# Transformer block with stick-breaking attention, causal convolution and product-key expert lookup

A Trainium2 kernel in raw Bass, and a series of changes to it. Each change is traced through the code, then its result is given.

The kernel runs eight blocks of 128 rows in five fronts; `timetable` spreads each front's steps over 1024 ticks, one tick per expert pick. For pick `t` GpSimd gathers a u row and a v row into two neighbouring cells of the 14-cell `ring`, VectorE dots u with `h2r`, ScalarE applies Gelu and builds `wmask`, and TensorE mixes v into `acc` pair by pair. The gather waits on `dots_done` and `pair_done` before it reuses cells, and `dot` waits on one of eight `uv_in` semaphores. TensorE also runs the projections, transposes and key scores of the fronts, with weights streamed by the sync engine and results passed through PSUM under counting semaphores. `rank` steps on VectorE turn each quarter's key scores into the 32 picks of that quarter.

## The inputs

The reference program's inputs, by name, type and shape:

~~~text
x: float32 [1, 1024, 1024]
norm1_g: float32 [1, 1024]
w_in: float32 [1, 1024, 3072]
q_norm_g: float32 [1, 64]
k_norm_g: float32 [1, 64]
conv_w: float32 [1, 3, 512]
sb_out_g: float32 [1, 512]
conv_out_g: float32 [1, 512]
w_out: float32 [1, 1024, 1024]
norm2_g: float32 [1, 1024]
peer_w_q: float32 [1, 1024, 2048]
peer_sub_keys: float32 [1, 2, 128, 128]
peer_u: float32 [1, 16384, 1024]
peer_v: float32 [1, 16384, 1024]
~~~

## The kernel

This version passes the check below. Parts that the changes do not touch are left out, as marked.

~~~python
from contextlib import ExitStack
import concourse.bass as bass
from concourse import mybir
F32 = mybir.dt.float32
U32 = mybir.dt.uint32
I32 = mybir.dt.int32
ALU = mybir.AluOpType
ACT = mybir.ActivationFunctionType
AX_X = mybir.AxisListType.X
P = 128
D = 1024
S = 1024
BLOCKS = S // P
KD = D // P
HEADS = 8
DH = 64
DSB = HEADS * DH
CH = DSB // P
SCALE = DH ** -0.5
PH = 8
TOPK = 16
NKEYS = 128
PICKS = PH * TOPK
HALF = P // 2
PAIRS = PICKS // 2
QUARTERS = 4
QPICKS = PICKS // QUARTERS
SLOTS = 8
U_HOLD, V_HOLD = 5, SLOTS
TURN = U_HOLD + V_HOLD
CELLS = TURN + 1
W_SLOTS = 3
X_SLOTS = 3
H_SLOTS = 2
G_SLOTS = 4
S_SLOTS = 7
MIX_LAG = 3
PIECES = 48
HELD = 11
EARLY = 32
SPARE = 5
TURN_OVER = SPARE + W_SLOTS
X_AT = (28, 30)
SPARE_END = 4 * TURN_OVER - W_SLOTS
FIRST_HELD = PIECES - HELD
FIRST_ROOM = FIRST_HELD - 6
LOAD_FROM = 8
WARM = 22
EPS = 1e-6
MASKED = -1e30
TAKEN = -3e38
MAGIC = float(0x5F3759DF)
SUPER = (1, 1, 2, 2, 2)
FIRST = [sum(SUPER[:f]) for f in range(len(SUPER))]
WHEN = [(-1, -1, 10), (8, 66, 84), (72, 224, 262), (262, 470, 514), (521, 732, 775)]
RANK_TIME = [0, 2, 4, 7, 9, 11, 14, 15, 17, 20, 25]
RANK_LEAD = 34
STORE_LATER, LOAD_LATER = 6, 10
X_LATE = 4
H2_AT = {3: 266, 5: 518, 7: 790}
PIECE_K, PIECE_V, PIECE_CONV, PIECE_OUT, PIECE_PEER = 4, 8, 12, 24, 32
EARLY_PICKS, FIRST_GATES, FIRST_PICKS = PIECE_PEER + 5, PIECE_PEER + 8, PIECE_PEER + 10
SOON = TOPK // 2
C_G1, C_CONV, C_GCV, C_GSB, C_GQ, C_GK, C_G2, C_END = 0, 8, 20, 24, 28, 29, 30, 38
def super_of(b):
    return max(f for f in range(len(SUPER)) if FIRST[f] <= b)
def heads_at_once(b):
    return max(1, min(HEADS, S // (P * (b + 1)) // 2 * 2))
def passes(b):
    return HEADS // heads_at_once(b)
PASS0 = [sum(passes(b) for b in range(b0)) for b0 in range(BLOCKS + 1)]
def cell(t):
    return U_HOLD * (t % TURN) % TURN
def home(f, j):
    if j >= FIRST_HELD:
        return "held", j - FIRST_HELD
    if f == 0:
        return ("early", j % CELLS) if j < EARLY else ("stream", 0)
    if f == 1 and j < SPARE_END and j % TURN_OVER < SPARE:
        return "spare", j % TURN_OVER
    if j >= FIRST_ROOM:
        kind, room = divmod(j - FIRST_ROOM, 3)
        if f <= room + 1:
            return ("vals", "keys")[kind], room + 1
    return "stream", 0
STREAM = [(f, j) for f in range(len(SUPER)) for j in range(PIECES) if home(f, j)[0] == "stream"]
PLACED = ([(0, j) for j in range(FIRST_HELD, PIECES)] + [(1, j) for j in range(SPARE)]
          + [(1, j) for j in range(FIRST_ROOM, FIRST_HELD)])
def piece_at(n, j):
    if n == 2 and PIECE_OUT <= j < PIECE_PEER:
        return PIECE_OUT + (0, 1, 4, 5, 2, 3, 6, 7)[j - PIECE_OUT]
    return j
def front_steps(f):
    n, blocks = SUPER[f], range(FIRST[f], FIRST[f] + SUPER[f])
    piece = (2.8, 2.0)[n - 1] * n
    def w(*pieces):
        if n == 1:
            return [(piece, ("w", j)) for j in pieces]
        return [(piece / 2, (half, j)) for j in pieces for half in ("v", "w")]
    def pause(ticks):
        return 0.0, ("pause", ticks)
    main = [(1.0, ("norm", blocks[0]))]
    for b in blocks[1:]:
        main += [pause(X_LATE if b >= X_SLOTS + 2 else 0), (1.0, ("norm", b))]
    main += [pause(1), (6.0, ("root1", blocks[0])), pause(6)]
    main += [(2.0, ("h_scale", b)) for b in blocks] + [pause(2)]
    main += [(3.0, ("h", b)) for b in blocks] + [(3.0, ("hT", b)) for b in blocks] + [pause(4)]
    main += w(*range(PIECE_V)) + [(1.0, ("qk_square", b)) for b in blocks] + w(8)
    main += [(6.0, ("qk_root", blocks[0]))] + w(9, 10) + [(3.0, ("qk_scale", b)) for b in blocks] + w(11)
    conv = []
    for c in range(CH):
        j = PIECE_CONV + 3 * c
        if n == 2 and c == 0:
            conv += w(j, j + 1) + [(3.0, ("qk_turn", blocks[0]))] + w(j + 2)
            conv += [(2.0 * n, ("conv", c)), (3.0, ("qk_turn", blocks[1]))]
        else:
            conv += w(*range(j, j + 3)) + [(2.0 * n, ("conv", c))]
    turns = [(b, p) for b in blocks for p in range(passes(b))]
    if n == 1:
        main += [pause(2), (3.0, ("qk_turn", blocks[0]))]
        attend = []
        for b, p in turns:
            attend += [(4.0, ("scores", b, p)), (6.0, ("stick", b, p)), (3.0, ("turn", b, p)),
                       (2.0, ("values", b, p))]
        attend += [(2.0, ("sb_turn", blocks[0])), (1.0, ("sb_sum", blocks[0])), (4.0, ("root2", blocks[0]))]
        main += conv[:3] + attend[:1] + conv[3:5] + attend[1:2] + conv[5:] + attend[2:3] + [(2.0, ("conv_sum",))]
# ... lines 127 to 129 left out
        main += w(24) if f == 0 else []
        for step, j in zip(rest[-a:], range(25 if f == 0 else 24, 28)):
            main += [step] + w(j)
        main += rest[len(rest) - a + (4 if f else 3):]
        main += [(1.5, ("add", 1, 0)), (1.5, ("add", 1, 1))]
        main += w(*range(28, 32)) + [(1.5, ("add", 0, 0)), (1.5, ("add", 0, 1))]
    else:
        main += conv[:-3] + [(4.0, ("scores", *turns[0]))] + conv[-3:]
        for s in range(len(turns) + 3):
            if s >= 3:
                b, p = turns[s - 3]
                main += [(2.0, ("values", b, p))]
            if 2 <= s < len(turns) + 2:
                main += [(3.0, ("turn", *turns[s - 2]))]
            if s >= 3 and p == passes(b) - 1:
                main += [(2.0, ("sb_turn", b))]
            if 0 < s < len(turns):
                main += [(4.0, ("scores", *turns[s]))]
            if 1 <= s < len(turns) + 1:
                main += [(6.0, ("stick", *turns[s - 1]))]
# ... lines 150 to 154 left out
        for half in range(2):
            for part in (1, 0):
                j = 24 + 4 * half + 2 * (1 - part)
                main += w(j, j + 1) + [(1.5 * n, ("add", part, half))]
    main += [pause(2 if n == 2 else 0)] + [(4.0, ("x_turn", b)) for b in blocks]
    main += [(2.0 if n == 2 else 0.0, ("g2", blocks[0]))] if f else []
    main += [(1.0, ("h2_square", b)) for b in blocks]
    main += [(4.0, ("h2_root", blocks[0])), (2.0, ("h2", blocks[0]))]
    main += [(0.0, ("h2_copy", blocks[0]))] if f else []
    lag, peers = (1 if f == 0 else 2), []
    for j in range(PIECES - PIECE_PEER + lag):
        if j < PIECES - PIECE_PEER:
            peers += w(PIECE_PEER + j)
        if f == 0 and j % 4 == 0 and j:
            peers.insert(len(peers) - 1, (0.5, ("part", j - lag)))
            peers.insert(len(peers) - 1, (1.0, ("key_scores", j // 4 - 1)))
        elif f == 0 and j == 2:
            peers.insert(len(peers) - 1, (0.5, ("part", j - lag)))
            peers.insert(len(peers) - 1, (0.0, ("key_scores_half",)))
        elif j >= lag:
            peers += [(0.5, ("part", j - lag))]
            if (j - lag) % 4 == 3:
                peers += [(1.0, ("key_scores", (j - lag) // 4))]
    if f:
        split = 1 + max(k for k, (_, step) in enumerate(peers) if step == ("key_scores", 0))
        return main + peers[:split], peers[split:]
    place = {step: 1 + k for k, (_, step) in enumerate(peers)}
    head, e, g, z = (place[step] for step in (("key_scores", 0), ("w", EARLY_PICKS), ("w", FIRST_GATES), ("w", FIRST_PICKS)))
    once = [(1.0, (name, *part)) for name, *part in (
        ("first_rank", 0), ("first_rank", 1), ("first_turn",), ("later_rank",), ("later_sums",), ("gate", 0, 0), ("later_look",),
        ("turn_picks", 0, 0))]
    return (main + peers[:head] + [(0.0, ("h2_copy", 0))] + once[:2] + peers[head:e] + once[2:5] + peers[e:g] + once[5:6]
            + peers[g:z] + once[6:]), peers[z:]
def rank_steps(b, q):
    names = [("rank", 0), ("rank", 1), ("rank", 2), ("combine", 0), ("combine", 1), ("combine", 2), ("gate",),
             ("look_up", 0), ("look_up", 1), ("look_up", 2), ("turn_picks",)]
    return [(1.0, (name, b, q, *part)) for name, *part in names]
VECTOR_RANK = {"rank": 1.9, "combine": 1.9, "look_up": 1.8}
VECTOR_SPARE = 1.2
def vector_load(out):
    busy, over = {}, 0.0
    for tick in range(BLOCKS * PICKS):
        for f, name, *args in out.get(tick, ()):
            n = SUPER[f]
            if name == "stick":
                over += 3.6 * heads_at_once(args[0]) * P * (args[0] + 1) / S
            over += {"root1": 2.4, "hT": 1.4, "qk_root": 2.4 + 1.3 * n, "qk_scale": 1.3, "conv": 1.3 + 0.7 * n, "sb_turn": 0.7,
                     "root2": 2.4, "add": 0.8 * n, "x_turn": 1.4, "h2_root": 2.4, "h2": 2.6}.get(name, 0.0)
        busy[tick] = over
        over = max(0.0, over - VECTOR_SPARE)
    return busy
def timetable():
    out = {}
    for f in range(len(SUPER)):
        a, middle, z = WHEN[f]
        for steps, lo, hi in zip(front_steps(f), (a, middle), (middle, z)):
            pauses = sum(step[1] for _, step in steps if step[0] == "pause") if hi > lo else 0
            total, so_far, paused = sum(length for length, _ in steps), 0.0, 0
            for length, step in steps:
                if step[0] == "pause":
                    paused += step[1] if hi > lo else 0
                    continue
                out.setdefault(lo + paused + int((hi - lo - pauses) * so_far / total), []).append((f, *step))
                so_far += length
    for b, tick in H2_AT.items():
        out.setdefault(tick, []).extend([(super_of(b), name, b) for name in ("g2", "h2", "h2_copy")])
    busy = vector_load(out)
    for r in range(1, BLOCKS * QUARTERS):
        before = -2
        b, q = divmod(r, QUARTERS)
        for (_, step), k in zip(rank_steps(b, q), RANK_TIME):
            start = QPICKS * r - RANK_LEAD
            tick = start + k if start >= 0 else -1 + k * (QPICKS * r - 10) // RANK_TIME[-1]
            if step[0] in VECTOR_RANK and start >= 0:
                soon = max(before + 1, tick)
                tick = min(range(soon, soon + 4), key=lambda at: (round(busy.get(at, 0.0), 1), at))
                busy[tick] = busy.get(tick, 0.0) + VECTOR_RANK[step[0]]
            before = tick = max(before, tick)
            out.setdefault(tick, []).append((super_of(b), *step))
    return out
STEPS = timetable()
TICKS = BLOCKS * PICKS
END = TICKS + 2 + MIX_LAG
def scored(b, q):
    f = super_of(b)
    return 4 * FIRST[f] + q * SUPER[f] + (b - FIRST[f]) + 1
def nth(b, q):
    return QUARTERS * b + q + 1
def score_slot(b, q):
    return 3 + q if b % 2 else q % 3
def score_slot_before(b, q):
    if b % 2:
        return nth(b - 2, q) if b > 1 else 0
    if q == 3:
        return nth(b, 0)
    return nth(b - 2, 3 if q == 0 else q) if b else 0
def build(nc, x, wstream, chan, keys, table, out):
    with ExitStack() as ctx:
        def sb(name, shape, dt=F32):
            return ctx.enter_context(nc.sbuf_tensor(name, shape, dt))
        def ps(name, shape):
            return ctx.enter_context(nc.psum_tensor(name, shape, F32))
        def sem(name):
            return ctx.enter_context(nc.semaphore(name))
        ring = sb("ring", [P, CELLS, D])
        w_ring = sb("w_ring", [P, W_SLOTS, 1024])
        w_held = sb("w_held", [P, HELD, 1024])
        kT = sb("kT", [P, CH, S])
        vals_sb = sb("vals_sb", [P, BLOCKS, DSB])
        xs = sb("xs", [P, X_SLOTS, D])
        h2r = sb("h2r", [P, H_SLOTS, 2, D])
        hT = sb("hT", [P, KD, 2 * P])
        rb = sb("rb", [P, S])
        rc = sb("rc", [P, S])
        rd = sb("rd", [P, S])
        qT = sb("qT", [P, 2, CH, P])
        cvT = sb("cvT", [P, CH, 2 * P])
        carry = sb("carry", [P, CH, 2])
        idx_t = sb("idx_t", [P, QUARTERS, 2, TOPK], U32)
        gate_t = sb("gate_t", [P, QUARTERS, 2, TOPK])
        scores = sb("scores", [P, S_SLOTS, 512])
        gmask = sb("gmask", [P, G_SLOTS, HALF])
        wmask = sb("wmask", [P, SLOTS, HALF])
        stack = sb("stack", [P, HALF])
        ident = sb("ident", [P, P])
# ... lines 280 to 305 left out
        invh = sb("invh", [P, 2])
        dots = sb("dots", [P, SLOTS])
        sb_sq = scores[:, 1, :]
        squares = rd
        pq = rd
        turned_over = hT[:].rearrange("p k t -> p (k t)")
        spare = (turned_over[:, 0:S], turned_over[:, S:2 * S])
        acc = ps("acc", [P, D])
# ... lines 314 to 328 left out
        w_in = [sem(f"w_in{i}") for i in range(W_SLOTS)]
        early_in = [sem(f"early_in{i}") for i in range(CELLS)]
        held_in = sem("held_in")
        spare_in = [sem(f"spare_in{i}") for i in range(SPARE)]
# ... lines 333 to 381 left out
        h2_copied = sem("h2_copied")
        uv_in = [sem(f"uv_in{i}") for i in range(SLOTS)]
        dots_done = sem("dots_done")
        gmask_ready = sem("gmask_ready")
        gelu_done = sem("gelu_done")
        wmask_ready = sem("wmask_ready")
        pair_done = sem("pair_done")
        acc_free = sem("acc_free")
        x_free = sem("x_free")
# ... lines 391 to 395 left out
        def wait(eng, s, value):
            if value > 0:
                eng.wait_ge(s, value)
        def grid(ap, n):
            return ap.rearrange("p (a b) -> p a b", a=n)
        def spread(ap, n):
            return ap.unsqueeze(2).to_broadcast([ap.shape[0], ap.shape[1], n])
        def heads_of(b, p):
            m, n = heads_at_once(b), P * (b + 1)
            return [(h, 0 if m == 1 else (h % 2) * 512 + (h % m) // 2 * n) for h in range(p * m, (p + 1) * m)]
        def weights(f, j):
# ... lines 407 to 415 left out
            if kind == "spare":
                return (xs[:, 2, :], h2r[:, 1, 0, :], h2r[:, 1, 1, :],
                    scores[:, 3:5, :].rearrange("p s d -> p (s d)"), scores[:, 5:7, :].rearrange("p s d -> p (s d)"))[at]
            return w_ring[:, STREAM.index((f, j)) % W_SLOTS, :]
        def conv_banks(n, c):
            return (po[:], bank_a, bank_b) if n == 2 and c % 2 == 0 else (po[:], bank_c, bank_d)
        def conv_room(n):
            flat = (qT[:, 1, :, :].rearrange("p c t -> p (c t)"), scores[:, 1:3, :].rearrange("p s d -> p (s d)"))[n - 1]
            wide = n * P
            return flat[:, 0:wide], flat[:, wide:2 * wide], flat[:, 2 * wide:3 * wide + 2]
        def sticks(b, p):
            f = super_of(b)
            return (rb, rc) if SUPER[f] == 1 or (PASS0[b] + p - PASS0[FIRST[f]]) % 2 == 0 else spare
        def span(ap, b):
            m, n = heads_at_once(b), P * (b + 1)
            return ap[:, 0:n] if m == 1 else grid(ap[:], 2)[:, :, 0:m // 2 * n]
        def by_head(ap, b, lo, hi):
            m, n = heads_at_once(b), P * (b + 1)
            if m == 1:
                return ap[:, lo:n + hi]
            return grid(ap[:], 2)[:, :, 0:m // 2 * n].rearrange("p k (a n) -> p k a n", n=n)[:, :, :, lo:n + hi]
        def raw(i):
            return (rd[:], cvT[:].rearrange("p c t -> p (c t)"))[i]
        def place(t):
            b, q, r, i = t // PICKS, t % PICKS // QPICKS, t % QPICKS // 2, t % 2
            return b, q, i, r
        def staged(b):
            return rb if b % 2 else h2r[:, 0, 0, :]
        def g2_place(b):
            return pz if b else acc
        def finish_tick(b):
            return PICKS * (b + 1) + 1
        block = ctx.enter_context(nc.Block())
        @block.sync
        def _(sp):
            def source(f, j):
                here = wstream[piece_at(SUPER[f], j)]
                return here.rearrange("p (c d) -> p c d", c=CH) if home(f, j)[0] == "keys" else here
            def piece(m):
                if m >= W_SLOTS:
                    f, j = STREAM[m - W_SLOTS]
                    sp.wait_ge(piece_done, f * PIECES + j + 1)
                f, j = STREAM[m]
                sp.dma_start(weights(f, j), source(f, j)).then_inc(w_in[m % W_SLOTS], 16)
            def early_piece(j):
                wait(sp, piece_done, j - CELLS + 1)
                sp.dma_start(weights(0, j), source(0, j)).then_inc(early_in[j % CELLS], 16)
            def placed_piece(f, j):
                kind, at = home(f, j)
                landed = spare_in[at] if kind == "spare" else {"held": held_in, "vals": room_in, "keys": room_in}[kind]
                sp.dma_start(weights(f, j), source(f, j)).then_inc(landed, 16)
            def load_x(b):
                wait(sp, x_free, b - X_SLOTS + 1)
                sp.dma_start(xs[:, b % X_SLOTS, :], x[b * P:(b + 1) * P, :]).then_inc(x_in[b % 2], 16)
            def store(b):
                for half in range(1 + (b == BLOCKS - 1)):
                    cols = slice(512 * half, D if b < BLOCKS - 1 else 512 * half + 512)
                    sp.wait_ge((acc_free, last_half)[half], (b + 1, 1)[half])
                    sp.dma_start(out[b * P:(b + 1) * P, cols], staged(b)[:, cols]).then_inc(y_out[b % 2], 16)
            def front(f, name, *args):
                if name == "w":
                    j = args[0]
                    if home(f, j)[0] == "stream" and STREAM.index((f, j)) + W_SLOTS < len(STREAM):
                        piece(STREAM.index((f, j)) + W_SLOTS)
                    if f == 0 and j + CELLS < EARLY:
                        early_piece(j + CELLS)
                    if f == 0 and 0 <= j - LOAD_FROM < len(PLACED):
                        placed_piece(*PLACED[j - LOAD_FROM])
# ... lines 484 to 489 left out
                        placed_piece(f, j + TURN_OVER)
                    if f == 1 and j in X_AT:
                        sp.wait_ge(piece_done, PIECES + SPARE_END - SPARE + 1)
                        load_x(2 + X_AT.index(j))
            for b in range(SUPER[0]):
                load_x(b)
            sp.dma_start(chan_sb[:], chan).then_inc(chan_in, 16)
            for j in range(CELLS):
                early_piece(j)
            sp.dma_start(keysT[:], keys).then_inc(consts_in, 16)
            for k in range(-1, END):
                for step in STEPS.get(k, ()):
                    front(*step)
                for b in range(BLOCKS):
                    if k == min(finish_tick(b) + (0 if b % 2 else STORE_LATER), END - 1):
                        store(b)
                    if b >= X_SLOTS + 1 and k == finish_tick(b - X_SLOTS - 1) + MIX_LAG + (0 if b % 2 else LOAD_LATER):
                        load_x(b)
            for i in range(2):
                sp.wait_ge(y_out[i], 16 * (BLOCKS // 2 + i))
        @block.gpsimd
        def _(pool):
            nc.gpsimd.memset(ident[:], 0.0).then_inc(cleared, 1)
            nc.gpsimd.iota(iota_i, [[1, TOPK]], base=0, channel_multiplier=0).then_inc(iota_set, 1)
            pool.wait_ge(cleared, 1)
            nc.gpsimd.affine_select(out=ident[:], in_=ident[:], compare_op=ALU.not_equal, fill=1.0, base=0,
                                    pattern=[[-1, P]], channel_multiplier=1).then_inc(ident_set, 1)
            nc.gpsimd.memset(ones[:], 1.0).then_inc(ones_set, 1)
            nc.gpsimd.memset(band[:], 0.0).then_inc(cleared, 1)
            pool.wait_ge(cleared, 2)
            nc.gpsimd.affine_select(out=band[:], in_=band[:], compare_op=ALU.is_gt, fill=MASKED, base=0,
                                    pattern=[[-1, P]], channel_multiplier=1).then_inc(band_set, 1)
            nc.gpsimd.memset(stack[:], 0.0).then_inc(cleared, 1)
            pool.wait_ge(cleared, 3)
            nc.gpsimd.affine_select(out=stack[:], in_=stack[:], compare_op=ALU.not_equal, fill=1.0, base=0,
                                    pattern=[[-1, HALF]], channel_multiplier=1).then_inc(cleared, 1)
            pool.wait_ge(cleared, 4)
            nc.gpsimd.affine_select(out=stack[:], in_=stack[:], compare_op=ALU.not_equal, fill=1.0, base=-HALF,
                                    pattern=[[-1, HALF]], channel_multiplier=1).then_inc(stack_set, 1)
            for t in range(TICKS):
                b, q, i, r = place(t)
                if t == 0:
                    pool.wait_ge(soon_kept, 1)
                elif t == 2 * SOON or t and t % QPICKS == 0:
                    pool.wait_ge(idx_kept, nth(b, q))
                if t % 2 == 0:
                    wait(pool, pair_done, (t - V_HOLD) // 2 + 1)
                wait(pool, dots_done, t - U_HOLD + 1)
                nc.gpsimd.indirect_dma_start(
                    out=ring[:, cell(t):cell(t) + 2, :].rearrange("p c d -> p (c d)"), out_offset=None, in_=table,
                    in_offset=bass.IndirectOffsetOnAxis(ap=idx_t[:, q, i, r:r + 1], axis=0),
                ).then_inc(uv_in[t % SLOTS], 16)
        @block.tensor
        def _(pe):
            def turn(dst, src, tiles):
                for t in range(tiles):
                    mm = nc.tensor.transpose(dst[:, t * P:(t + 1) * P], src[:, t * P:(t + 1) * P], ident[:])
                return mm
            def by_rows(w, o, left, k0, first, last):
                for k in range(2):
                    mm = nc.tensor.matmul(o, left(k0 + k), w[:, k * 512:(k + 1) * 512],
                                          start=first and k == 0, stop=last and k == 1)
                return mm
            def by_columns(w, o, n, half_turned=0, ks=range(KD)):
                for k in ks:
                    if half_turned and k % 4 == 0:
                        pe.wait_ge(h2T_ready, half_turned + k // 4)
                    left = w[:, k // 2, k % 2 * P:(k % 2 + 1) * P] if len(w.shape) == 3 else w[:, k * P:(k + 1) * P]
                    mm = nc.tensor.matmul(o, left, hT[:, k, 0:n * P],
                                          start=(k == 0), stop=(k == KD - 1))
                return mm
            def key_scores(f, j):
                n, c = SUPER[f], j % 4
                pe.wait_ge(pq_ready, 16 * f + j - PIECE_PEER + 1)
                if c == 0:
                    wait(pe, s_ready, 4 * FIRST[f] + (j - PIECE_PEER) // 4 * n)
                    if f and j == PIECE_PEER:
                        pe.wait_ge(h2_ready, FIRST[f] + 1)
                for i in range(n):
                    o = bank_b if f == 0 and j < PIECE_PEER + 4 and c > 1 else (bank_a, bank_b)[i]
                    mm = nc.tensor.matmul(o[:, c * P:(c + 1) * P],
                                          pq[:, c * 256 + i * P:c * 256 + (i + 1) * P],
                                          keysT[:, (c % 2) * NKEYS:(c % 2 + 1) * NKEYS], start=True, stop=True)
                mm.then_inc(s_part, 1)
            def product(f, j, begins=True, ends=True):
                n, b0 = SUPER[f], FIRST[f]
                if begins:
                    product_waits(f, j)
                blocks = range(0 if begins else 1, n if ends else 1)
                ks = range(0 if begins else KD // 2, KD if ends else KD // 2)
                w = weights(f, j)
                if j < PIECE_CONV:
                    banks = ((bank_a, bank_b), (bank_c, bank_d), (bank_a, bank_b))[j // 4]
                    for i in blocks:
                        mm = by_rows(w, banks[i], lambda k: hT[:, k, i * P:(i + 1) * P], 2 * (j % 4),
                                     j % 4 == 0, j % 4 == 3)
                elif j < PIECE_OUT:
                    c, i = (j - PIECE_CONV) // 3, (j - PIECE_CONV) % 3
                    mm = by_columns(w, conv_banks(n, c)[i][:, 0:n * P], n, 0, ks)
                elif j < PIECE_PEER:
                    piece = piece_at(n, j) - PIECE_OUT
                    part, half, k = piece // 4, piece % 4 // 2, piece % 2
# ... lines 592 to 600 left out
            def product_waits(f, j):
                n, b0 = SUPER[f], FIRST[f]
                kind, at = home(f, j)
                if kind == "stream":
                    m = STREAM.index((f, j))
                    pe.wait_ge(w_in[m % W_SLOTS], 16 * (m // W_SLOTS + 1))
                elif kind == "early":
                    pe.wait_ge(early_in[at], 16 * (j // CELLS + 1))
                elif kind == "held":
                    pe.wait_ge(held_in, 16 * HELD)
                elif kind == "spare":
                    pe.wait_ge(spare_in[at], 16 * (j // TURN_OVER + 1))
                else:
                    pe.wait_ge(room_in, 16 * (FIRST_HELD - FIRST_ROOM))
                if j < PIECE_CONV:
# ... lines 616 to 619 left out
                    if j == PIECE_V:
                        pe.wait_ge(q_kept, f + 1)
                elif j < PIECE_OUT:
                    c, i = (j - PIECE_CONV) // 3, (j - PIECE_CONV) % 3
                    if n == 2 and j == PIECE_CONV + 1:
# ... lines 625 to 627 left out
                    if n == 1:
                        wait(pe, (xc_kept, u_ready, cv_ready)[i], 4 * f + c)
                    elif i == 0:
                        wait(pe, xc_kept, 4 * f + c)
                    elif c > 1:
                        pe.wait_ge((u_ready, cv_ready)[i - 1], 4 * f + c - 1)
                elif j < PIECE_PEER:
                    piece = piece_at(n, j) - PIECE_OUT
                    part, half, k = piece // 4, piece % 4 // 2, piece % 2
# ... lines 637 to 645 left out
            def g2_rows(b):
                for k in range(KD):
                    mm = nc.tensor.matmul(g2_place(b)[:, k * P:(k + 1) * P],
                                          chan_sb[:, C_G2 + k:C_G2 + k + 1].to_broadcast([P, P]), ident[:],
                                          start=True, stop=True)
                mm.then_inc(g2_set, 1)
            def front(f, name, *args):
                n, b0 = SUPER[f], FIRST[f]
                b = args[0] if args else 0
                i = b - b0
                if name == "h":
# ... lines 657 to 661 left out
                    for half in range(2):
                        cols = slice(512 * half, 512 * half + 512)
                        turn((pt, pz)[i][:, cols], (rb, rc)[i][:, cols], KD // 2).then_inc(h_turned, 1)
                if name == "v":
                    product(f, args[0], ends=False)
                if name == "w":
                    product(f, args[0], begins=n == 1)
                if name == "part":
                    key_scores(f, PIECE_PEER + args[0])
                if name == "qk_turn":
                    pe.wait_ge(qk_norm, b + 1)
                    pe.wait_ge(k_kept, f + 1)
                    wait(pe, qkT_ready, 2 * b)
                    turn(pt, (rb, rc)[i], 8).then_inc(qk_turned, 1)
                if name == "conv_sum":
                    pe.wait_ge(cvT_ready, 4 * f + 4)
# ... lines 678 to 683 left out
                    mm.then_inc(cv_ss, 1)
                if name == "scores":
                    p, keys_n = args[1], P * (b + 1)
                    pe.wait_ge(qkT_ready, 2 * b + 2)
# ... lines 688 to 692 left out
                    query = lambda h: qT[DH * (h % 2):DH * (h % 2) + DH, i, h // 2, :]
                    key = lambda h, lo, hi: kT[DH * (h % 2):DH * (h % 2) + DH, h // 2, lo:hi]
                    if m > 1:
                        for h, o in here if b else ():
# ... lines 697 to 704 left out
                    for h, o in here if m == 1 else ():
                        for lo in range(0, keys_n, 512):
                            hi = min(keys_n, lo + 512)
                            mm = nc.tensor.matmul(pz[:, o + lo:o + hi], query(h), key(h, lo, hi), start=True,
                                                  stop=hi < keys_n)
# ... lines 710 to 773 left out
            def small_bank(what):
                wait(pe, idx_kept, small_uses["picks"])
                wait(pe, gate_kept, small_uses["picks"])
                wait(pe, sum_kept, small_uses["sums"])
                small_uses[what] += 1
            def mix(p):
# ... lines 780 to 789 left out
                for half in range(2):
# ... lines 791 to 796 left out
                    if p == BLOCKS * PAIRS - 1 and half == 0:
                        mm.then_inc(half_summed, 1)
                mm.then_inc(pair_done, 1)
            pe.wait_ge(ident_set, 1)
            pe.wait_ge(ones_set, 1)
# ... lines 802 to 815 left out
        def _(act):
            copy = ACT.Copy
            def front(f, name, *args):
# ... lines 819 to 866 left out
                if name == "scores":
# ... lines 868 to 870 left out
                    first = PASS0[b] + p - (n - 1)
                    wait(act, a_turned, max(first, PASS0[b0]))
                    stay, leave = sticks(b, p)
                    nc.scalar.activation(span(leave, b), span(pz, b), ACT.Sigmoid, scale=-SCALE)
# ... lines 875 to 928 left out
            def gate_mask(p):
                if 2 * p % QPICKS == 0:
                    b, q, _, _ = place(2 * p)
                    act.wait_ge(gate_kept, nth(b, q))
                for t in (2 * p, 2 * p + 1):
                    b, q, i, r = place(t)
                    a = nc.scalar.activation(gmask[:, t % G_SLOTS, :], stack[:], copy,
                                             scale=gate_t[:, q, i, r:r + 1])
                a.then_inc(gmask_ready, 1)
            def weigh(p):
                lo = 2 * p % SLOTS
                act.wait_ge(dots_done, 2 * p + 2)
                nc.scalar.activation(dots[:, lo:lo + 2], dots[:, lo:lo + 2], ACT.Gelu).then_inc(gelu_done, 1)
                act.wait_ge(gmask_ready, p + 1)
                act.wait_ge(gelu_done, p + 1)
                for t in (2 * p, 2 * p + 1):
                    slot = t % SLOTS
                    a = nc.scalar.activation(wmask[:, slot, :], gmask[:, t % G_SLOTS, :], copy,
                                             scale=dots[:, slot:slot + 1])
                a.then_inc(wmask_ready, 1)
            def finish(b):
                cols = slice(0, D if b < BLOCKS - 1 else 512)
                if b < BLOCKS - 1:
                    act.wait_ge(pair_done, (b + 1) * PAIRS)
                else:
                    act.wait_ge(half_summed, 1)
                    act.wait_ge(y_out[b % 2], 16 * (b // 2))
                nc.scalar.activation(staged(b)[:, cols], acc[:, cols], copy).then_inc(acc_free, 1)
# ... lines 957 to 973 left out
        def _(dve):
            V = nc.vector
            count = {"here": 0}
            def step(ins):
                ins.then_inc(own_v, 1)
                count["here"] += 1
            def settle(but=0):
                wait(dve, own_v, count["here"] - but)
# ... lines 982 to 1000 left out
            def stick(b, p):
                dve.wait_ge(beta_ready, PASS0[b] + p + 1)
                n = P * (b + 1)
                stay, leave = sticks(b, p)
                for h, o in heads_of(b, p):
                    back = leave[:, o:o + n][:, ::-1]
                    step(V.tensor_tensor_scan(back, back, back, 1.0, ALU.mult, ALU.bypass))
                settle()
                a = by_head(stay, b, 0, -1)
                V.tensor_tensor(a, a, by_head(leave, b, 1, 0), ALU.mult).then_inc(a_ready, 1)
            def best(c, lo):
                return sum_v[:, c, lo:lo + 8]
            def add_lists(room):
                first = top_v[:, 0:4:2, :].unsqueeze(3).to_broadcast([P, 2, TOPK, TOPK])
                second = top_v[:, 1:4:2, :].unsqueeze(2).to_broadcast([P, 2, TOPK, TOPK])
                step(V.tensor_tensor(room.rearrange("p (h i j) -> p h i j", h=2, i=TOPK), first, second, ALU.add))
# ... lines 1017 to 1057 left out
            def first_turn():
                dve.wait_ge(soon_turned, 1)
                V.tensor_copy(idx_t[:, 0, :, 0:SOON], grid(pick_cols, 2)[:, :, 0:SOON]).then_inc(soon_kept, 1)
            def later_rank():
                here = lambda c: scores[:, score_slot(0, 0), c * NKEYS:(c + 1) * NKEYS]
                for c in range(4):
                    step(V.match_replace(here(c), top_v[:, c, 0:8], here(c), TAKEN))
                for c in range(4):
                    settle(3)
                    step(V.max(top_v[:, c, 8:16], here(c)))
                for c in range(4):
                    settle(3)
                    step(V.max_index(top_i[:, c, 8:16], top_v[:, c, 8:16], here(c)))
# ... lines 1071 to 1159 left out
                def matches(h):
                    step(V.tensor_tensor(grid(room, 32), iota_f[:].unsqueeze(1).to_broadcast([P, 32, TOPK]),
                                         spread(at(h), TOPK), ALU.is_equal))
                def times(h):
                    step(V.tensor_tensor(match, match, top_f[:, 2 * h:2 * h + 2, :].unsqueeze(2)
                                         .to_broadcast([P, 2, TOPK, TOPK]), ALU.mult))
                def looked_up(h):
                    step(V.tensor_reduce(at(h), grid(room, 32), AX_X, ALU.add))
# ... lines 1168 to 1198 left out
            def front(f, name, *args):
# ... lines 1200 to 1305 left out
                if name == "turn_picks":
                    q = args[1]
                    dve.wait_ge(idx_turned, nth(b, q))
                    if b:
                        dve.wait_ge(gmask_ready, ((b - 1) * PICKS + (q + 1) * QPICKS) // 2)
                    turned = grid(pick_cols, 2)
                    new = SOON if b == q == 0 else 0
# ... lines 1313 to 1319 left out
            def dot(t):
                b, _, i, _ = place(t)
                u = ring[:, cell(t), :]
                if t % PICKS == 0:
                    dve.wait_ge(h2_copied, b + 1)
                dve.wait_ge(uv_in[t % SLOTS], 16 * (t // SLOTS + 1))
                V.tensor_tensor_reduce(u, u, h2r[:, b % H_SLOTS, i, :], 1.0, 0.0, ALU.mult, ALU.add,
                                       dots[:, t % SLOTS:t % SLOTS + 1]).then_inc(dots_done, 1)
            def finish_half(b):
                dve.wait_ge(pair_done, (b + 1) * PAIRS)
                dve.wait_ge(y_out[b % 2], 16 * (b // 2))
                V.tensor_copy(staged(b)[:, 512:D], acc[:, 512:D]).then_inc(last_half, 1)
# ... lines 1332 to 1344 left out
def kernel(x, norm1_g, w_in, q_norm_g, k_norm_g, conv_w, sb_out_g, conv_out_g, w_out, norm2_g, peer_w_q,
# ... lines 1346 to 1349 left out
    def by_rows(w):
        n = w.shape[1] // 512
        w = w.reshape(4, 2, P, n, 512).transpose(3, 0, 2, 1, 4)
        return w.reshape(4 * n, P, 1024)
    def by_columns(w):
        n = w.shape[1] // P
        return w.reshape(KD, P, n, P).transpose(2, 1, 0, 3).reshape(n, P, 1024)
    def conv_first(pieces):
        return pieces.reshape(2, 2, 2, P, 1024)[:, ::-1].transpose(1, 0, 2, 3, 4).reshape(8, P, 1024)
# ... lines 1359 to 1378 left out
    ins = [nc.dram_tensor(k, v.shape, F32, kind="ExternalInput").ap() for k, v in arrays.items()]
    out = nc.dram_tensor("y_out_dram", (S, D), F32, kind="ExternalOutput").ap()
# ... lines 1381 to 1384 left out
~~~

## The check

Each version is built for the chip and then run in the instruction-level simulator with its race detector on. The run must end, and the outputs must be finite and agree with the reference within bounds. A version can fail by a data race (a PSUM bank conflict among them), a semaphore race, a deadlock, NaN or inf, wrong values, a read of memory that it has not written, or a refusal by the build. The simulator fills memory that was never written with NaN and refuses most reads of bytes that still belong to an earlier tile.

## Change 1, to the kernel above

~~~diff
--- before.py
+++ after.py
@@ -52,9 +52,11 @@
 MAGIC = float(0x5F3759DF)
 SUPER = (1, 1, 2, 2, 2)
 FIRST = [sum(SUPER[:f]) for f in range(len(SUPER))]
-WHEN = [(-1, -1, 10), (8, 66, 84), (72, 224, 262), (262, 470, 514), (521, 732, 775)]
+REST_BEGIN = 3
+WHEN = [(-1, -1, 16), (8, 66, 84), (72, 224, 262), (262, 470, 514), (521, 732, 775)]
 RANK_TIME = [0, 2, 4, 7, 9, 11, 14, 15, 17, 20, 25]
 RANK_LEAD = 34
+RANK_BEGIN = 2
 STORE_LATER, LOAD_LATER = 6, 10
 X_LATE = 4
 H2_AT = {3: 266, 5: 518, 7: 790}
@@ -207,7 +209,7 @@
     out = {}
     for f in range(len(SUPER)):
         a, middle, z = WHEN[f]
-        for steps, lo, hi in zip(front_steps(f), (a, middle), (middle, z)):
+        for steps, lo, hi in zip(front_steps(f), (a, middle if f else REST_BEGIN), (middle, z)):
             pauses = sum(step[1] for _, step in steps if step[0] == "pause") if hi > lo else 0
             total, so_far, paused = sum(length for length, _ in steps), 0.0, 0
             for length, step in steps:
@@ -224,7 +226,7 @@
         b, q = divmod(r, QUARTERS)
         for (_, step), k in zip(rank_steps(b, q), RANK_TIME):
             start = QPICKS * r - RANK_LEAD
-            tick = start + k if start >= 0 else -1 + k * (QPICKS * r - 10) // RANK_TIME[-1]
+            tick = start + k if start >= 0 else RANK_BEGIN + k * (QPICKS * r - 10 - RANK_BEGIN) // RANK_TIME[-1]
             if step[0] in VECTOR_RANK and start >= 0:
                 soon = max(before + 1, tick)
                 tick = min(range(soon, soon + 4), key=lambda at: (round(busy.get(at, 0.0), 1), at))
@@ -532,9 +534,9 @@
                     pool.wait_ge(soon_kept, 1)
                 elif t == 2 * SOON or t and t % QPICKS == 0:
                     pool.wait_ge(idx_kept, nth(b, q))
-                if t % 2 == 0:
-                    wait(pool, pair_done, (t - V_HOLD) // 2 + 1)
-                wait(pool, dots_done, t - U_HOLD + 1)
+                wait(pool, pair_done, (t - V_HOLD) // 2 + 1)
+                if cell(t) + 2 < CELLS:
+                    wait(pool, dots_done, t - U_HOLD + 1)
                 nc.gpsimd.indirect_dma_start(
                     out=ring[:, cell(t):cell(t) + 2, :].rearrange("p c d -> p (c d)"), out_offset=None, in_=table,
                     in_offset=bass.IndirectOffsetOnAxis(ap=idx_t[:, q, i, r:r + 1], axis=0),
~~~

The change starts the rest of front 0 at tick 3 and ends it at 16, moves the first rank steps, and makes every gather wait on `pair_done` but skip `dots_done` at the last cell. Two things are to be checked: whether front 0's remaining steps finish with `hT` and `rd` before front 1 overwrites them, and whether `pair_done` alone frees both cells of a gather without `dots_done`.

Front 0's rest now has `lo` 3 and `hi` 16. Its lengths sum to 19.5 and its last step begins at 19, so that step stands at 3 + int(13 * 19 / 19.5) = 15. Front 1 starts at 8, and its pauses of 1, 6 and 2 keep `h` at tick 17 or later. The transposes thus queue behind front 0's products, PE completes matmuls in program order, and `hT` is refilled from them. `rd` is `pq`, `squares` and `raw(0)`: front 1's writes to it follow `h` as well. Its `norm` overlaps peer steps by design, since front 2's stands at 72 among front 1's, which run to 83. The moved `rank` steps, those of quarter 1, read scores that front 0 still makes at tick -1.

`cell(t)` is 5t mod 13. The u cell last held the v row of pick t - 8, or at cell 0 the u row of t - 13, the v cell the u row of t - 5. Every gather awaits `pair_done` of `(t - V_HOLD) // 2 + 1`, which includes the pair of t - 8. Only cell 12 skips `dots_done`; its second cell, 13, is written by no u row and last held the v row of t - 13. That pair is older, so one wait frees both cells.

Verdict: it passes the check.

Result: the version passed the check.

## Change 2, to the kernel above

~~~diff
--- before.py
+++ after.py
@@ -26,7 +26,7 @@
 QUARTERS = 4
 QPICKS = PICKS // QUARTERS
 SLOTS = 8
-U_HOLD, V_HOLD = 5, SLOTS
+U_HOLD, V_HOLD = 6, 7
 TURN = U_HOLD + V_HOLD
 CELLS = TURN + 1
 W_SLOTS = 3
@@ -70,7 +70,7 @@
     return HEADS // heads_at_once(b)
 PASS0 = [sum(passes(b) for b in range(b0)) for b0 in range(BLOCKS + 1)]
 def cell(t):
-    return U_HOLD * (t % TURN) % TURN
+    return -t * pow(U_HOLD, -1, TURN) % TURN
 def home(f, j):
     if j >= FIRST_HELD:
         return "held", j - FIRST_HELD
@@ -532,9 +532,12 @@
                     pool.wait_ge(soon_kept, 1)
                 elif t == 2 * SOON or t and t % QPICKS == 0:
                     pool.wait_ge(idx_kept, nth(b, q))
-                if t % 2 == 0:
+                if cell(t) > 0:
                     wait(pool, pair_done, (t - V_HOLD) // 2 + 1)
-                wait(pool, dots_done, t - U_HOLD + 1)
+                if cell(t) + 2 < CELLS:
+                    wait(pool, dots_done, t - U_HOLD + 1)
+                elif t >= TURN:
+                    pool.wait_ge(pair_done, (t - TURN) // 2 + 1)
                 nc.gpsimd.indirect_dma_start(
                     out=ring[:, cell(t):cell(t) + 2, :].rearrange("p c d -> p (c d)"), out_offset=None, in_=table,
                     in_offset=bass.IndirectOffsetOnAxis(ap=idx_t[:, q, i, r:r + 1], axis=0),
~~~

The change sets `U_HOLD, V_HOLD` to 6 and 7, derives `cell` from the inverse of `U_HOLD`, and makes the gather's waits depend on the cell. Two things are to be checked: whether each gather's waits cover the last readers of both `ring` cells it overwrites, and whether `dots[:, t % SLOTS]` is released before `dot` rewrites it, including where `cell(t)` is 0.

`pow(6, -1, 13)` is 11, so `cell(t)` is -11t, which is 2t mod 13. A u row is overwritten by a v row when 2k = -1 mod 13, k = 6; a v row by a u row when 2k = 1, k = 7. For cells 1 to 11 the gather awaits `pair_done` through the pair of t - 7 and `dots_done` of t - 5, which counts pick t - 6. Cell 0 is never a v cell: it last held the u row of t - 13, which the same `dots_done` counts. Cell 13 is never a u cell: the gather at cell 12 awaits the pair of t - 7 and the older pair of t - 13.

`dot(t)` reuses the slot of `dots` that `weigh` read for pick t - 8, and it starts after gather t has landed. With `cell(t)` above 0 that gather awaited the pair of t - 7, so t - 8 is mixed. With `cell(t)` 0, gather t - 1 sits at cell 11 and awaited `(t - 8) // 2 + 1` pairs on the same queue. For t = 26 that is 10 pairs, picks 0 to 19, and slot 2 last served pick 18.

Verdict: it passes the check.

Result: the version passed the check.

## Change 3, on top of change 2

~~~diff
--- before.py
+++ after.py
@@ -70,7 +70,7 @@
     return HEADS // heads_at_once(b)
 PASS0 = [sum(passes(b) for b in range(b0)) for b0 in range(BLOCKS + 1)]
 def cell(t):
-    return -t * pow(U_HOLD, -1, TURN) % TURN
+    return U_HOLD * (t % TURN) % TURN
 def home(f, j):
     if j >= FIRST_HELD:
         return "held", j - FIRST_HELD
~~~

The change returns `cell` to `U_HOLD * (t % TURN) % TURN` while the holds stay 6 and 7 and the gather's waits stay as they are. Two things are to be checked: whether the u row of a pick stays in `ring` until the `dots_done` count that the overwriting gather awaits, and whether its v row stays until the `pair_done` count awaited for that cell.

With `U_HOLD` 6 and `TURN` 13, `cell(t)` is 6t mod 13. A u row at cell c is overwritten by the v row of the gather whose cell is c - 1, and 6k = -1 mod 13 gives k = 2. The gather still awaits `dots_done` of `t - U_HOLD + 1`, a count for a row that is to live six picks.

Gather 1 has cell 6 and fills cells 6 and 7. Gather 3 has cell 18 mod 13 = 5 and fills cells 5 and 6. At t = 3 the `pair_done` value is (3 - 7) // 2 + 1 = -1 and the `dots_done` value is -2; `wait` skips both, and `t >= TURN` is not reached. So GpSimd issues gather 3 with nothing awaited since gather 1. The Trainium skill's DMA page says two DMAs on one queue are not ordered in their writes, so both may write cell 6 of `ring` at once, and the u row of pick 1 may be gone before `dot(1)` reads it.

For the v row, 6k = 1 gives k = 11, and the awaited pair of t - 7 is later than that of t - 11, so no later u row overwrites it too early. The u row is the fault.

Verdict: it fails with a data race.

Result: the version failed with a data race.

~~~text
RaceCondition: Single-core race (core 0)
WRITE(ring) without proper synchronization with prior op WRITE(ring) that updates uv_in1 to 16, but this WRITE only waited on uv_in1 >= 0. Both are SDMA packets (numbered per (queue, engine) ring, over the whole run, in the order their producers registered them): prior is packets on SWDGE queue 0 (qPoolDynamic) engines 0,1,2,3,4,5,6,7,8,9,10,11,12,13,14,15 (#1 on engine 0); current is packets on SWDGE queue 0 (qPoolDynamic) engines 0,1,2,3,4,5,6,7,8,9,10,11,12,13,14,15 (#3 on engine 0): same ring (engine 0), but no packet from #1 up to (not including) #3 carries DMB or WB, and a bit on the lat [cut]
[cut]
~~~

## Change 4, on top of change 2

~~~diff
--- before.py
+++ after.py
@@ -26,7 +26,7 @@
 QUARTERS = 4
 QPICKS = PICKS // QUARTERS
 SLOTS = 8
-U_HOLD, V_HOLD = 6, 7
+U_HOLD, V_HOLD = 5, SLOTS
 TURN = U_HOLD + V_HOLD
 CELLS = TURN + 1
 W_SLOTS = 3
~~~

The change returns `U_HOLD, V_HOLD` to 5 and `SLOTS`, keeping the inverse form of `cell` and the gather's waits that depend on the cell. Two things are to be checked: whether both `ring` cells of every gather are free under the wait chosen for its cell, and whether `weigh` has finished with `dots[:, t % SLOTS]` before `dot(t)` rewrites it when `cell(t)` is 0.

`pow(5, -1, 13)` is 8, and -8 is 5 mod 13, so `cell(t)` is 5t mod 13. The u cell last held the v row of t - 8, the v cell the u row of t - 5. Cells 1 to 12 await the pair of t - 8, cells 0 to 11 the dot of t - 5, and cell 13 last held the v row of t - 13, which the `elif` also awaits. Cell 0 held the u row of t - 13, covered by `dots_done`. `ring` is safe.

`dot(t)` writes `dots[:, t % SLOTS]`, last read by `weigh` for pick t - 8. Its own wait is on `uv_in`, so its order behind ScalarE comes from the `pair_done` that GpSimd awaited. At t = 26 the cell is 130 mod 13 = 0, and that wait is skipped. The last one before it is gather 25's: (25 - 8) // 2 + 1 = 9 pairs, picks 0 to 17.

Slot 2 belongs to pick 18, in pair 9. Gather 26 awaits only `dots_done` of 22, a count from VectorE itself. `dot(26)` can overwrite slot 2 while `weigh(9)` still reads it as `scale`.

Verdict: it fails with a data race.

Result: the version failed with a data race.

~~~text
RaceCondition: Single-core race (core 0)
WRITE(dots) without proper synchronization with prior op READ(dots) which is Activation instruction #103, but this WRITE is only synchronized with Activation instructions through #99.
Prior Instruction I-12219 : ACT Activation wait:S[gelu_done]>=10 out=[dt.float32@wmask_set+128:[[512, 128], [1, 64]]] in=[dt.float32@gmask_set+128:[[256, 128], [1, 64]], 0, dt.float32@dots_set+2:[[8, 128], [1, 1]], 0] func=ActivationFunctionType.Copy 
[cut]
~~~

## Change 5, on top of change 2

~~~diff
--- before.py
+++ after.py
@@ -26,7 +26,7 @@
 QUARTERS = 4
 QPICKS = PICKS // QUARTERS
 SLOTS = 8
-U_HOLD, V_HOLD = 6, 7
+U_HOLD, V_HOLD = 5, SLOTS
 TURN = U_HOLD + V_HOLD
 CELLS = TURN + 1
 W_SLOTS = 3
@@ -55,6 +55,7 @@
 WHEN = [(-1, -1, 10), (8, 66, 84), (72, 224, 262), (262, 470, 514), (521, 732, 775)]
 RANK_TIME = [0, 2, 4, 7, 9, 11, 14, 15, 17, 20, 25]
 RANK_LEAD = 34
+RANK_BEGIN = 2
 STORE_LATER, LOAD_LATER = 6, 10
 X_LATE = 4
 H2_AT = {3: 266, 5: 518, 7: 790}
@@ -532,12 +533,9 @@
                     pool.wait_ge(soon_kept, 1)
                 elif t == 2 * SOON or t and t % QPICKS == 0:
                     pool.wait_ge(idx_kept, nth(b, q))
-                if cell(t) > 0:
-                    wait(pool, pair_done, (t - V_HOLD) // 2 + 1)
+                wait(pool, pair_done, (t - V_HOLD) // 2 + 1)
                 if cell(t) + 2 < CELLS:
                     wait(pool, dots_done, t - U_HOLD + 1)
-                elif t >= TURN:
-                    pool.wait_ge(pair_done, (t - TURN) // 2 + 1)
                 nc.gpsimd.indirect_dma_start(
                     out=ring[:, cell(t):cell(t) + 2, :].rearrange("p c d -> p (c d)"), out_offset=None, in_=table,
                     in_offset=bass.IndirectOffsetOnAxis(ap=idx_t[:, q, i, r:r + 1], axis=0),
~~~

The change returns the holds to 5 and `SLOTS`, makes every gather wait on `pair_done`, keeps `dots_done` for all but the last cell, and defines `RANK_BEGIN`. Two things are to be checked: whether `pair_done` alone frees both `ring` cells of a gather that skips `dots_done`, and whether the slots of `dots` and `uv_in` are released before pick `t` reuses them.

With holds 5 and 8, `pow(5, -1, 13)` is 8 and -8 is 5 mod 13, so `cell(t)` is 5t mod 13. Then 5 * 5 = -1 and 5 * 8 = 1 mod 13: the v cell last held the u row of t - 5, the u cell the v row of t - 8. Only cell 12 fails `cell(t) + 2 < CELLS`. Its cells are 12, which held the v row of t - 8, and 13, which no u row ever enters and which held the v row of t - 13. `pair_done` of `(t - V_HOLD) // 2 + 1` counts both pairs. Cell 0 held the u row of t - 13, inside the `dots_done` count of t - 4.

`dots` and `uv_in` have 8 slots, so pick t reuses those of t - 8. Every gather now awaits the pair of t - 8 itself, also at cell 0: at t = 26 it awaits 10 pairs, picks 0 to 19, and slot 2 last served pick 18. A mixed pair has been through `weigh`, which awaited its `dots_done`, and `dot` had awaited `uv_in` before. Both slots are released when gather t is issued.

`RANK_BEGIN` is read by no line.

Verdict: it passes the check.

Result: the version passed the check.

## Change 6, on top of change 1

~~~diff
--- before.py
+++ after.py
@@ -53,7 +53,7 @@
 SUPER = (1, 1, 2, 2, 2)
 FIRST = [sum(SUPER[:f]) for f in range(len(SUPER))]
 REST_BEGIN = 3
-WHEN = [(-1, -1, 16), (8, 66, 84), (72, 224, 262), (262, 470, 514), (521, 732, 775)]
+WHEN = [(-1, -1, 16), (8, 66, 84), (72, 212, 258), (262, 470, 514), (521, 726, 775)]
 RANK_TIME = [0, 2, 4, 7, 9, 11, 14, 15, 17, 20, 25]
 RANK_LEAD = 34
 RANK_BEGIN = 2
@@ -72,7 +72,7 @@
     return HEADS // heads_at_once(b)
 PASS0 = [sum(passes(b) for b in range(b0)) for b0 in range(BLOCKS + 1)]
 def cell(t):
-    return U_HOLD * (t % TURN) % TURN
+    return -t * pow(U_HOLD, -1, TURN) % TURN
 def home(f, j):
     if j >= FIRST_HELD:
         return "held", j - FIRST_HELD
@@ -205,6 +205,28 @@
         busy[tick] = over
         over = max(0.0, over - VECTOR_SPARE)
     return busy
+TENSOR_TIME = {"w": 1.85, "v": 1.85, "scores": 1.8, "values": 1.4, "turn": 1.6, "h": 1.0, "qk_turn": 0.9, "x_turn": 1.1,
+               "key_scores": 1.4, "part": 0.3}
+TENSOR_TICK, TENSOR_SUM, TENSOR_LATE = 2.68, 0.97, 1.0
+def levelled(wanted):
+    out, queues, late = {}, [[] for _ in SUPER], 0.0
+    for tick in sorted(wanted):
+        for step in wanted[tick]:
+            queues[step[0]].append((tick, step))
+    for tick in range(min(wanted), BLOCKS * PICKS):
+        late = max(0.0, late + TENSOR_SUM - TENSOR_TICK) if tick >= 0 else 0.0
+        for queue in queues:
+            while queue and queue[0][0] <= tick:
+                step = queue[0][1]
+                needs = TENSOR_TIME.get(step[1], 0.0) if tick >= 0 else 0.0
+                if needs and late + needs > TENSOR_LATE + TENSOR_TIME["w"]:
+                    break
+                if step[1] == "h" and step[0] and queues[step[0] - 1]:
+                    break
+                late += needs
+                out.setdefault(tick, []).append(step)
+                queue.pop(0)
+    return out
 def timetable():
     out = {}
     for f in range(len(SUPER)):
@@ -218,6 +240,7 @@
                     continue
                 out.setdefault(lo + paused + int((hi - lo - pauses) * so_far / total), []).append((f, *step))
                 so_far += length
+    out = levelled(out)
     for b, tick in H2_AT.items():
         out.setdefault(tick, []).extend([(super_of(b), name, b) for name in ("g2", "h2", "h2_copy")])
     busy = vector_load(out)
@@ -534,9 +557,9 @@
                     pool.wait_ge(soon_kept, 1)
                 elif t == 2 * SOON or t and t % QPICKS == 0:
                     pool.wait_ge(idx_kept, nth(b, q))
-                wait(pool, pair_done, (t - V_HOLD) // 2 + 1)
-                if cell(t) + 2 < CELLS:
-                    wait(pool, dots_done, t - U_HOLD + 1)
+                if t % 2 == 0:
+                    wait(pool, pair_done, (t - V_HOLD) // 2 + 1)
+                wait(pool, dots_done, t - U_HOLD + 1)
                 nc.gpsimd.indirect_dma_start(
                     out=ring[:, cell(t):cell(t) + 2, :].rearrange("p c d -> p (c d)"), out_offset=None, in_=table,
                     in_offset=bass.IndirectOffsetOnAxis(ap=idx_t[:, q, i, r:r + 1], axis=0),
~~~

The change passes the fronts' steps through a new `levelled`, which delays them by tensor load, moves two entries of `WHEN`, rewrites `cell`, and restores the gather's earlier waits. Two things are to be checked: whether delayed `key_scores` still precede the unlevelled `rank` steps closely enough to avoid a circular wait, and whether the hold on `h` keeps `hT` intact until the previous front has read it.

`levelled` pops each front's queue in order and refuses a weighted step that would lift `late` above 2.85; 1.71 drains per tick. The `key_scores` of quarter 0 that close the first parts of fronts 2, 3 and 4 are wanted at ticks 211, 469 and 725. The peer steps up to them weigh 12 * 1.85 + 4 * 0.3 + 1.4 = 24.8, wanted within about ten ticks and admitted within fifteen, so they slip by at most six ticks, to 217, 475 and 731. The first `rank` steps on them stand at `QPICKS * r - RANK_LEAD`: 222, 478 and 734. Front 1's, wanted at 65, has until 94, and later quarters come 32 ticks apart with a lighter load. No `rank` stands before its scores, so at no `rank` does VectorE halt for work queued behind its own dots.

`h` leaves its queue only when `queues[step[0] - 1]` is empty, so PE's transposes follow the previous front's `w` 47 and all its `part` steps. PE completes matmuls in program order, so the transposes that raise `h_turned` end after the last read of `hT`, and `part` 15 has awaited the full `pq_ready`.

For 5 and 8 the new `cell` is again 5t mod 13, which the restored waits fit.

Verdict: it passes the check.

Result: the version passed the check.

## Change 7, to the kernel above

~~~diff
--- before.py
+++ after.py
@@ -26,7 +26,7 @@
 QUARTERS = 4
 QPICKS = PICKS // QUARTERS
 SLOTS = 8
-U_HOLD, V_HOLD = 5, SLOTS
+U_HOLD, V_HOLD = 6, 7
 TURN = U_HOLD + V_HOLD
 CELLS = TURN + 1
 W_SLOTS = 3
@@ -70,7 +70,7 @@
     return HEADS // heads_at_once(b)
 PASS0 = [sum(passes(b) for b in range(b0)) for b0 in range(BLOCKS + 1)]
 def cell(t):
-    return U_HOLD * (t % TURN) % TURN
+    return -t * pow(U_HOLD, -1, TURN) % TURN
 def home(f, j):
     if j >= FIRST_HELD:
         return "held", j - FIRST_HELD
~~~

The change sets `U_HOLD, V_HOLD` to 6 and 7 and derives `cell` from the inverse of `U_HOLD`, leaving the gather's waits as written. Two things are to be checked: whether the new `cell` gives u and v rows in `ring` the lifetimes that 6 and 7 state, and whether a `pair_done` wait at even `t` alone also covers the v row that an odd `t` overwrites.

`pow(6, -1, 13)` is 11, so `cell(t)` is 2t mod 13. A u row at cell c is overwritten by the v row of pick t + k with 2k = -1 mod 13, k = 6; a v row at c + 1 by a u row with 2k = 1, k = 7. The lifetimes are the 6 and 7 that the holds state, and every gather awaits `dots_done` of t - 5, which counts the u row of t - 6.

The v row of t - 7 needs the pair of t - 7. For even t the wait is `(t - V_HOLD) // 2 + 1`, whose last pair is t - 8 and t - 7. For odd t no wait is issued, and the one at t - 1 ends with the pair of t - 9 and t - 8, one pair short.

Gather 0 puts its v row in cell 1. Gather 7 has cell 14 mod 13 = 1 and writes its u row there. Gather 6's `pair_done` value is (6 - 7) // 2 + 1 = 0, which `wait` skips, and gather 7 awaits only `dots_done` of 2. Nothing holds it back until `mix(0)` has read cell 1, so the matmul on pick 0's v row meets the new write to `ring`.

Verdict: it fails with a data race.

Result: the version failed with a data race.

~~~text
RaceCondition: Single-core race (core 0)
READ(ring) without proper synchronization with prior op WRITE(ring) that updates uv_in7 to 16, but this READ only waited on uv_in7 >= 0. The prior op is SDMA packets on SWDGE queue 0 (qPoolDynamic) engines 0,1,2,3,4,5,6,7,8,9,10,11,12,13,14,15 (#7 on engine 0).
Prior Instruction I-479 :  PL DMACopy out=[dt.float32@ring_set+1024:[[14336, 128], [1, 2048]]] in=[dt.float32@table_uv_set:[[2048, 16384], [1, 2048]], dt.uint32@idx_t_set+19:[[128, 128], [1, 1]], R[Pool_last_index_477]] queue=qPoolDynamic mode=Copy oob_is_err=True cce_op=AluOpType.bypass single_packet=False ant_dge_precooked=False  update:S[uv_in7]+=16
[cut]
~~~
